# A change to a kernel

A Trainium2 kernel in Tile. Each change is traced through the code before it is run; then its result is given, and at the end why.

## The inputs

From the reference program:

~~~python
D_MODEL = 1024
BATCH = 1
SEQ = 256
DEPTH = 2
D_MIX = D_MODEL
SB_HEAD_DIM = 64
SB_HEADS = (D_MIX // 2) // SB_HEAD_DIM
SB_WIDTH = SB_HEADS * SB_HEAD_DIM
SB_BLOCK = 128
GLA_HEADS = 4
GLA_DV = (D_MIX // 2) // GLA_HEADS
GLA_DK = GLA_DV // 2
GLA_K_WIDTH = GLA_HEADS * GLA_DK
GLA_V_WIDTH = GLA_HEADS * GLA_DV
GLA_RANK = 16
GLA_GATE_NORM = 16.0
GLA_CHUNK = 64
D_IN_PROJ = 3 * SB_WIDTH + 2 * GLA_K_WIDTH + 2 * GLA_V_WIDTH + GLA_RANK
N_GROUPS = 4
EXPERTS_PER_GROUP = 8
TOP_K_IN_GROUP = 2
D_EXPERT = 256
N_MOD = 6
EPS = 1e-6
GRID_W = 64
ROPE_THETA = 10000.0
NEG_INF = -1e30
Q_BLOCK = 128
MLA_HEADS = 4
MLA_Q_RANK = 192
MLA_KV_RANK = 128
MLA_NOPE_DIM = 64
MLA_ROPE_DIM = 32
MLA_V_DIM = 64
DIFF_HEADS = 4
DIFF_QK_DIM = 32
DIFF_V_DIM = 64
SWA_Q_HEADS = 4
SWA_KV_HEADS = 2
SWA_GROUP = SWA_Q_HEADS // SWA_KV_HEADS
SWA_HEAD_DIM = 64
WINDOW = 128
SWA_BLOCK = 128
NA_HEADS = 4
NA_HEAD_DIM = 64
NA_ROWS_MAX = 8
NA_COLS = 16
D_FF = 4 * D_MODEL
def setup_inputs(seed=0):
    out = dict(first_inputs(seed))
    for name, value in second_inputs(seed + 1).items():
        if name != "x":
            out[name + "_2"] = value
    return out
def setup_inputs(seed=0):
    import zlib
    import numpy as np
    out = dict(_drawn_inputs(seed))
    spreads = {}
    factors = {'norm_mix': 2.989,
     'b_gk': 2.969,
     'q_gain': 8.0,
     'k_gain': 5.098,
     'gla_gain': 5.491,
     'b_router_grp': 24.198,
     'b_router_exp': 17.467,
     'mla_q_norm_g_2': 13.916,
     'diff_lambda_k1_2': 2.923,
     'diff_lambda_q2_2': 4.029,
     'diff_lambda_k2_2': 8.0,
     'diff_subln_g_2': 8.728,
     'swa_sinks_2': 8.0,
     'norm_ffn': 5.751,
     'mla_kv_norm_g_2': 3.412,
     'na_rpb_2': 4.207,
     'out_g_mla_2': 6.679,
     'out_g_swa_2': 5.666,
     'out_g_na_2': 6.193,
     'norm2_g_2': 3.384}
    for name, (base, spread) in spreads.items():
        noise = np.random.default_rng([zlib.crc32(name.encode()), seed]).standard_normal(out[name].shape)
        drawn = base * np.exp(spread * noise) if base else spread * noise
        out[name] = __import__('jax').numpy.asarray(drawn.astype(out[name].dtype))
    for name, factor in factors.items():
        out[name] = (out[name] * factor).astype(out[name].dtype)
    return out
~~~

## The kernel

This version passes the check below. Parts that the changes do not touch are left out, as marked.

~~~python
import itertools
import math
from contextlib import ExitStack
import numpy as np
import concourse.bass as bass
from concourse import mybir
F32 = mybir.dt.float32
F32R = mybir.dt.float32r
I32 = mybir.dt.int32
AF = mybir.ActivationFunctionType
ALU = mybir.AluOpType
AX = mybir.AxisListType
PSUM = bass.MemoryType.PSUM
P = 128
S = 256
D = 1024
KT = D // P
# ... lines 18 to 24 stand in the diff
CST = {}
def _cst_layout():
    col = 0
    for name, n in (
        ("ident", 128), ("tri16", 128), ("strict", 128), ("ones", 128), ("iota", 32), ("desc4", 4), ("desc8", 8),
# ... lines 30 to 32 left out
        ("rows", 128),
    ):
        CST[name] = (col, n)
# ... lines 36 to 38 left out
CST_1, CST_2 = CST["end"][0], CST["end2"][0]
SM = {}
def _sm_layout():
    col = 0
    for name, n in (
        ("nm", 8), ("nf", 8), ("qg", 1), ("kg", 1), ("gg", 1), ("rb", 36), ("n1", 8), ("n2", 8),
# ... lines 45 to 51 left out
class Kern:
# ... lines 53 to 56 left out
        self.wp = pool("wp", NSTREAM)
        self.n = 0
        self.pin = False
# ... lines 60 to 65 left out
    def ps(self, tag="tr"):
        return self.pp.tile([P, 512], F32, tag="p_" + tag, name=self.name("p_" + tag), bufs=self.nb[tag])
    def pd(self):
        return self.ps("d")
    def tl(self, pool, shape, tag, dt=F32, bufs=None):
        kw = {} if bufs is None else {"bufs": bufs}
        return pool.tile(shape, dt, tag=tag, name=self.name(tag), **kw)
    def c(self, name):
        a, n = CST[name]
        if a >= CST_1:
            return self.cst2[:, a - CST_1 : a - CST_1 + n]
        return self.cst[:, a : a + n]
    def s(self, l, name, i=None, n=1):
        a, w = SM[name]
        a += l * N_SM
        if i is None:
            return self.sm[:, a : a + w]
        return self.sm[:, a + i : a + i + n]
    def mm(self, out, lhsT, rhs, start, stop, skip=False):
        self.keep(self.nc.tensor.matmul(out, lhsT, rhs, start=start, stop=stop, skip_group_check=skip))
    def tr(self, out, in_, n=P):
# ... lines 87 to 90 left out
    def all(self, gen):
        for _ in gen:
            pass
        return self.got
    def plan(self, items):
        self.items, self.sent, self.ready, self.held = items, 0, [], {}
        self.free = [self.wp] * NSTREAM
    def more(self, pool):
        self.wx = pool
        self.free += [pool] * NMORE
    def pump(self):
        while self.sent < len(self.items) and self.free:
            src, shape, last = self.items[self.sent]
# ... lines 104 to 117 left out
    def next(self):
        self.pump()
        w, pool = self.ready.pop(0)
        self.held[id(w)] = (w, pool)
        return w
# ... lines 123 to 125 left out
    def rstd(self, ss, n, div, pool, rows=P):
# ... lines 127 to 131 left out
        nc.scalar.activation(y, y, AF.Exp, scale=-0.5)
# ... lines 133 to 138 left out
    def x_sq(self, t, h, pool, bufs=None):
        junk = self.tl(pool, [P, 512], "b2", bufs=bufs)
        self.nc.scalar.activation(junk, self.x[:, t, h * 512 : (h + 1) * 512], AF.Square, accum_out=self.xss[:, t, h : h + 1])
    def x_rstd(self, pool):
        sm = self.tl(pool, [P, 2], "x_sm")
        self.nc.vector.tensor_tensor(sm, self.xss[:, :, 0], self.xss[:, :, 1], op=ALU.add)
        return self.rstd(sm, 2, D, pool)
# ... lines 146 to 172 left out
    def dense_feat(self, w, act, tag="d"):
# ... lines 174 to 176 left out
        for half in range(2):
            o = self.ps(tag)
            for f in range(2):
                c0 = (half * 2 + f) * P
# ... lines 181 to 195 left out
        self.nc.vector.tensor_tensor(lo, src, hi.bitcast(F32), op=ALU.subtract)
    def hilo_ps(self, hi, lo, ps, gain=None):
# ... lines 198 to 206 left out
    def setup(self):
# ... lines 208 to 211 left out
        self.cst = self.tl(self.cp, [P, CST_1], "cst")
# ... lines 213 to 222 left out
        nc.scalar.activation(e, cc, AF.Exp, scale=-1.0)
        nc.vector.tensor_scalar(e, e, 1.0, None, op0=ALU.add)
# ... lines 225 to 227 left out
        nc.vector.tensor_copy(self.crep, e[:, :].unsqueeze(2).to_broadcast([P, KT, 32]))
        self.xss = self.tl(self.cp, [P, 2, 2], "xss")
        self.mod = [self.tl(self.cp, [P, 48], f"mod{l}") for l in range(2)]
        self.gf = self.tl(self.fp, [P, D], "gf")
# ... lines 232 to 234 left out
    def small(self, l, queue):
# ... lines 236 to 239 left out
        queue.dma_start(self.gk, d["gk"][l])
        self.rw = self.tl(self.fp, [P, KT, 36], "rw")
        queue.dma_start(self.rw, d["rw"][l])
    def ada(self, l, b, pool, tag="o", tag2="tr"):
# ... lines 244 to 250 stand in the diff
            for kk in range(2):
                for g in range(4):
                    if nt == 4:
                        k, rhs = 2 * j + kk, w[:, kk, g * 512 : (g + 1) * 512]
                    else:
                        i = 2 * kk + g % 2
# ... lines 257 to 266 stand in the diff
            for j in range(4):
                o, u = pt[:, j * n : (j + 1) * n], rows[:, j * P : (j + 1) * P]
                if n == 4:
                    self.mm(o, u, pick, True, True, True)
                else:
                    self.mm(o, u, pick[:, 0::2], True, False, True)
                    self.mm(o, u, pick[:, 1::2], False, True, True)
            nc.vector.tensor_copy(
                self.mod[l][:, b * 16 : b * 16 + 4 * n].rearrange("p (g j) -> p j g", j=4),
# ... lines 276 to 291 stand in the diff
    def mod_cols(self, l, shift, scale, gain, pool):
        nc = self.nc
        A = self.tl(pool, [P, KT], "modA")
        nc.vector.scalar_tensor_tensor(A, self.mod[l][:, scale * 8 : scale * 8 + 8], 1.0, gain, op0=ALU.add, op1=ALU.mult)
        return A, self.mod[l][:, shift * 8 : shift * 8 + 8]
    def xn(self, pool, xn=None):
        r = self.x_rstd(pool)
        parts = []
        for i in range(4):
            cs = slice(i * S, (i + 1) * S)
            u = xn[:, :, cs] if xn is not None else self.tl(pool, [P, 2, S], "b2x", bufs=4)
            self.nc.vector.tensor_scalar(u[:, 0, :], self.x[:, 0, cs], r[:, 0:1], None, op0=ALU.mult)
            self.nc.scalar.activation(u[:, 1, :], self.x[:, 1, cs], AF.Copy, scale=r[:, 1:2])
            parts.append(u)
        return parts
    def transposed(self, src, k0, tag="tr"):
        ps = self.ps(tag)
        for i in range(2):
            for t in range(2):
                self.tr(ps[:, i * S + t * P : i * S + (t + 1) * P], src[:, t, (k0 + i) * P : (k0 + i + 1) * P])
        return ps
    def modulated(self, xn, A, B, pool, act=None, f32=None, xT=None):
        nc = self.nc
        for k2 in range(KT // 2):
            ps = xT[k2] if xT else self.transposed(xn[k2], 0)
            for i in range(2):
                k = 2 * k2 + i
                src, a, b = ps[:, i * S : (i + 1) * S], A[:, k : k + 1], B[:, k : k + 1]
                if f32 is not None and k % 2:
                    nc.vector.tensor_scalar(f32[:, k, :], src, a, b, op0=ALU.mult, op1=ALU.add)
                elif f32 is not None:
                    nc.scalar.activation(f32[:, k, :], src, AF.Identity, scale=a, bias=b)
                else:
                    t = self.tl(pool, [P, S], "b2")
                    nc.scalar.activation(t, src, AF.Identity, scale=a, bias=b)
                    nc.vector.tensor_copy(act[0][:, k, :], t)
                    nc.vector.tensor_tensor(act[1][:, k, :], t, act[0][:, k, :].bitcast(F32), op=ALU.subtract)
    def logsig(self, y, shape, pool, tag):
        nc = self.nc
        a = self.tl(pool, shape, tag + "a", bufs=1)
        nc.scalar.activation(a, y, AF.Abs)
        nc.scalar.activation(a, a, AF.Exp, scale=-1.0)
# ... lines 334 to 337 left out
    def mixer1(self, l):
        nc, tc = self.nc, self.tc
        with ExitStack() as es:
            self.pin = True
# ... lines 342 to 344 left out
            o1 = es.enter_context(tc.tile_pool(name=f"o1{l}", bufs=1))
            self.banks(es, d=2, z=3, o=1, tr=2)
            if l == 0:
                for t in range(2):
                    for h in range(2):
                        self.x_sq(t, h, wk)
                u = self.tl(wk, [P, 2, 512], "b4", bufs=1)[:, 0, 0:384]
                nc.sync.dma_start(u, self.d["cst"][:, CST_2 : CST_2 + 384])
# ... lines 353 to 367 stand in the diff
                for k in range(KT):
                    self.products(o, w, act, [k], 0, KT - 1, 512)
                    if k < KT - 1:
                        yield
                self.done(w)
                self.got = o
                yield
# ... lines 375 to 394 stand in the diff
                for i in range(2):
                    ps = self.transposed(qn, 2 * i)
                    for pr in range(2):
# ... lines 398 to 404 stand in the diff
                w = self.next()
                o = self.dense_feat(w, act, "z")
                self.done(w)
                gqk = self.tl(gp, [P, 4, S], "gqk")
                for i in range(2):
                    nc.scalar.copy(gqk[:, 2 * i : 2 * i + 2, :], o[i].rearrange("p (a b) -> p a b", b=S))
                lrT = self.low_rank(act, wk)
                g = self.gla(l, gqk, gv, lrT, wk, gp, o1)
                steps(ada, 1)
                next(g)
                q = tok()
# ... lines 416 to 423 stand in the diff
                next(g)
                steps(k, 3)
# ... lines 426 to 437 stand in the diff
            for t in range(2):
                nc.scalar.copy(v[:, t, :], self.got[t])
            ms = [None] * 4
            act_of = lambda i: lambda k, ts: (ms[k][:, i, ts] if k < 4 else mg[i][:, k, ts])
            mix = [act_of(0), act_of(1)]
            ws, y = [], []
            def out(h, ks):
                if len(ws) == h:
                    ws.append(self.next())
                    y.append([self.ps("dz"[h]), self.ps("dz"[h])])
                for k in ks:
                    self.products(y[h], ws[h], mix, [k], 0, 3, 512)
                    yield
            def gate():
                yield from tok()
                gr = self.tl(kp, [P, 2, 512], "gr")
                for t in range(2):
                    ls = self.logsig(self.got[t], [P, 512], wk, "ls")
# ... lines 456 to 461 stand in the diff
                self.gla_out(l, self.on, mg)
                yield from out(0, (4, 5, 6, 7, 2))
            mg = None
            fill = gate()
            head = self.stick(l, qkT, v, ms, wk, kp)
            for n in STICK:
                next(head, None)
                for _ in range(n):
                    next(fill)
            for _ in head:
# ... lines 472 to 482 stand in the diff
                    u = self.tl(wk, [P, 512], "b2")
# ... lines 484 to 489 stand in the diff
        z_, sp_, w_, o_ = {}, {}, {}, {}
        def scores(h):
            hs = slice(64 * (h % 2), 64 * (h % 2) + 64)
            z = z_[h] = self.ps("z")
            q, k = qkT[h // 2][hs, 0, :], qkT[h // 2][hs, 1, :]
# ... lines 495 to 500 left out
            nc.scalar.activation(a, a, AF.Exp, scale=-1.0)
            nc.scalar.activation(a, a, AF.Ln, bias=1.0)
            sp = a
            nc.vector.scalar_tensor_tensor(sp, z[:, :384], 0.0, a, op0=ALU.max, op1=ALU.add)
# ... lines 505 to 509 left out
        def sums(h):
            z = z_[h]
            sh, sl = sp_.pop(h)
            for part in (sh, sl):
                self.mm(z[:, 0:S], self.ntri, part[:, 0:S], False, False, True)
                self.mm(z[:, P:S], self.nones, part[:, S:384], False, False, True)
                self.mm(z[:, S:384], self.ntri, part[:, S:384], False, part is sl, True)
            w = w_[h] = self.tl(kp, [P, 384], "s_a", bufs=3)
            nc.scalar.activation(w, z[:, :384], AF.Exp)
        def values(h):
            hs = slice(64 * (h % 2), 64 * (h % 2) + 64)
            w = w_.pop(h)
            if h % 2 == 0:
                o_[0] = self.ps("o")
            o = o_[0]
            self.mm(o[hs, 0:S], v[:, 0, h * 64 : h * 64 + 64], w[:, 0:S], True, False, True)
            self.mm(o[hs, P:S], v[:, 1, h * 64 : h * 64 + 64], w[:, S:384], False, True, True)
            if h % 2:
                m = self.tl(wk, [P, 2, S], "b2x", F32R, bufs=4)
                self.hilo_ps(m[:, 0, :], m[:, 1, :], o[:, :S])
                ms[h // 2] = m
# ... lines 531 to 541 stand in the diff
        for i, (kk, a) in enumerate((kk, a) for kk in range(2) for a in act):
            for g in range(4):
                k = 2 * g + kk
                self.mm(po[32 * g : 32 * g + 32, :S], self.lw[:, k, :], a[:, k, :].bitcast(F32), i == 0, i == 3)
# ... lines 546 to 548 left out
    def gla(self, l, gqk, gv, lrT, wk, gp, o1):
# ... lines 550 to 553 left out
        lg = self.logsig(y, [P, 512], wk, "ls")
        yield
        b = self.ps()
        for f in range(2):
            for t in range(2):
                self.mm(b[:, f * S + t * P : f * S + (t + 1) * P], lg[:, t * S + f * P : t * S + (f + 1) * P],
# ... lines 560 to 562 left out
        bl = self.tl(o1, [P, 8], "g_bl")
# ... lines 564 to 566 left out
        nc.vector.tensor_tensor(kd.rearrange("p (n c) -> p n c", c=64), bl.unsqueeze(2).to_broadcast([P, 8, 64]), b3,
# ... lines 568 to 574 left out
        nc.scalar.activation(enb, b, AF.Exp, scale=-1.0)
# ... lines 576 to 586 left out
        for par in range(2):
            p = self.ps("z")
            for f in range(2):
                for t in range(2):
                    ts = slice(t * P, (t + 1) * P)
                    hs = slice(64 * par, 64 * par + 64)
# ... lines 593 to 609 left out
        for n, src in ((1, kv[1][:, 0:S]), (2, kv[0][:, S:512])):
# ... lines 611 to 615 left out
        for par in range(2):
            for f in range(2):
                h = 2 * f + par
                hs = slice(64 * par, 64 * par + 64)
                for t in range(2):
                    cs = slice((f * 2 + t) * P, (f * 2 + t + 1) * P)
                    self.mm(op[par][:, cs], sc[:, par, f * 2 + t, :], gv[:, t, h * P : (h + 1) * P], True, False, True)
                    for half in range(2):
                        n = 2 * t + half
                        if n:
                            self.mm(op[par][64 * half : 64 * half + 64, cs], qd[hs, f, n * 64 : n * 64 + 64],
                                    st[hs, n - 1, f, :], False, n in (1, 3), True)
        on = self.tl(o1, [P, 2, 512], "g_on")
        ss = self.tl(o1, [P, 8], "g_ss")
        for par in range(2):
            sq = self.tl(wk, [P, 512], "b2")
            nc.scalar.activation(sq, op[par], AF.Square)
            nc.vector.tensor_reduce(ss[:, par * 4 : par * 4 + 4], sq.rearrange("p (a b) -> p a b", b=P), axis=AX.X, op=ALU.add)
            nc.scalar.copy(on[:, par, :], op[par])
        self.on, self.r_on = on, self.rstd(ss, 8, P, o1)
        yield
    def gla_gated(self, l, on, r, gr):
        nc = self.nc
        for par in range(2):
            u = on[:, par, :].rearrange("p (a b) -> p a b", b=P)
            nc.vector.tensor_tensor(u, u, r[:, par * 4 : par * 4 + 4].unsqueeze(2).to_broadcast([P, 4, P]), op=ALU.mult)
# ... lines 642 to 645 left out
    def gla_out(self, l, on, mix):
        for f in range(2):
            ps = self.ps()
            for par in range(2):
                for t in range(2):
                    self.tr(ps[:, par * S + t * P : par * S + (t + 1) * P], on[:, par, (2 * f + t) * P : (2 * f + t + 1) * P])
# ... lines 652 to 743 stand in the diff
            nc.vector.tensor_reduce(cnt, pr[:, 64:96], axis=AX.X, op=ALU.max)
            cnti = self.tl(big, [1, 1], "cnti", I32)
            nc.vector.tensor_copy(cnti, cnt[0:1, :])
            over = self.tl(big, [P, 2, 32], "over")
# ... lines 748 to 753 stand in the diff
                xg = self.tl(wk, [P, KT, P], "xg")
                qs = slice(q * P, (q + 1) * P)
                for k4 in range(2):
                    ps = self.ps("d")
                    for i in range(4):
                        ks = slice((4 * k4 + i) * P, (4 * k4 + i + 1) * P)
                        for t in range(2):
                            self.mm(ps[:, i * P : (i + 1) * P], xn[:, t, ks], pm[:, t, qs], t == 0, t == 1)
                    for i in range(4):
                        k = 4 * k4 + i
                        src = ps[:, i * P : (i + 1) * P]
                        if i % 2:
                            nc.scalar.activation(xg[:, k, :], src, AF.Identity, scale=A[:, k : k + 1], bias=B[:, k : k + 1])
                        else:
                            nc.vector.tensor_scalar(xg[:, k, :], src, A[:, k : k + 1], B[:, k : k + 1], op0=ALU.mult, op1=ALU.add)
                return xg
            def weights(q):
                pc = self.tl(wk, [P, 2, P], "pc")
                for t in range(2):
                    nc.gpsimd.tensor_tensor(pc[:, t, :].rearrange("p (e r) -> p e r", r=CAP),
                                            pm[:, t, q * P : (q + 1) * P].rearrange("p (e r) -> p e r", r=CAP),
                                            comb[:, t, 4 * q : 4 * q + 4].unsqueeze(2).to_broadcast([P, 4, CAP]), op=ALU.mult)
                ps = self.ps("d")
                for t in range(2):
                    self.tr(ps[:, t * P : (t + 1) * P], pc[:, t, :])
                pct = self.tl(wk, [P, S], "pct")
                nc.vector.tensor_copy(pct, ps[:, :S])
# ... lines 781 to 786 stand in the diff
                    w = self.next()
                    for kk in range(2):
                        k = 2 * j + kk
                        for e in range(4):
                            self.mm(pg[32 * e : 32 * e + 32, :], xg[:, k, 32 * e : 32 * e + 32], w[:, e, kk, :],
# ... lines 792 to 797 left out
                nc.scalar.activation(sg, pg[:, 0:256], AF.Silu)
# ... lines 799 to 801 left out
                nc.vector.tensor_tensor(hh, sg, pg[:, 256:512], op=ALU.mult)
                pt = self.ps("d")
                for f in range(2):
                    self.tr(pt[:, f * P : (f + 1) * P], hh[:, f * P : (f + 1) * P])
# ... lines 806 to 808 left out
                for f in range(2):
                    w = self.next()
# ... lines 811 to 815 left out
                ys = self.tl(wk, [P, D], "e_y")
                for h in range(2):
                    hs = slice(h * 512, (h + 1) * 512)
                    nc.vector.tensor_tensor(ys[:, hs], pd[h], gf[:, hs], op=ALU.mult)
                for h in range(2):
                    for t in range(2):
                        self.mm(y[t * 2 + h], pct[:, t * P : (t + 1) * P], ys[:, h * 512 : (h + 1) * 512], q == 0, q == 7)
                if q == 3:
# ... lines 824 to 837 stand in the diff
            for t in range(2):
                nc.vector.tensor_copy(ov[:, t, :], over[:, t, bass.ds(q * 4, 4)])
            for e in range(4):
                es = slice(e * 1024, (e + 1) * 1024)
                for t in range(2):
                    pg = self.ps("g")
                    for j in range(4):
                        w = self.tl(big, [P, 2, 512], "o_w")
                        nc.sync.dma_start(w, wm[l, bass.ds(q, 1), j, :, es].rearrange("a p (k n) -> p (a k) n", n=512))
                        for kk in range(2):
                            k = 2 * j + kk
                            self.mm(pg, hT[:, k, t * P : (t + 1) * P], w[:, kk, :], k == 0, k == KT - 1)
                    sg = self.tl(wk, [P, 256], "e_s")
                    nc.scalar.activation(sg, pg[:, 0:256], AF.Silu)
                    hh = self.tl(wk, [P, 256], "e_h")
                    nc.vector.scalar_tensor_tensor(hh, sg, ov[:, t, e : e + 1], pg[:, 256:512], op0=ALU.mult, op1=ALU.mult)
                    pt = self.ps("d")
                    for f in range(2):
                        self.tr(pt[:, f * P : (f + 1) * P], hh[:, f * P : (f + 1) * P])
                    ht = self.tl(wk, [P, 2, P], "e_t")
                    nc.vector.tensor_copy(ht, pt[:, :S].rearrange("p (f b) -> p f b", b=P))
                    pd = [self.ps("d"), self.ps("d")]
                    for f in range(2):
                        w = self.tl(big, [P, 2, 512], "o_w")
                        nc.sync.dma_start(w, wm[l, bass.ds(q, 1), 4 + f, :, es].rearrange("a p (k n) -> p (a k) n", n=512))
                        for h in range(2):
                            self.mm(pd[h], ht[:, f, :], w[:, h, :], f == 0, f == 1)
                    for h in range(2):
                        hs = slice(h * 512, (h + 1) * 512)
                        u = self.tl(wk, [P, 512], "e_u")
                        nc.vector.tensor_tensor(u, pd[h], gf[:, hs], op=ALU.mult)
                        nc.vector.tensor_tensor(self.x[:, t, hs], self.x[:, t, hs], u, op=ALU.add)
# ... lines 870 to 872 left out
        for k2 in range(KT // 2):
# ... lines 874 to 887 left out
        nc.vector.tensor_tensor(dst, src, cos.unsqueeze(1).to_broadcast([P, heads, dim]), op=ALU.mult)
        nc.vector.tensor_tensor(dst, dst, u, op=ALU.add)
    def softmax(self, src, scale, nm, sm, wk, sink=None):
# ... lines 891 to 904 left out
        ps = self.ps("sc")
# ... lines 906 to 910 left out
        ps = self.ps()
# ... lines 912 to 928 left out
        ps = self.transposed(on, 0)
        for i in range(2):
            self.hilo_ps(mix[0][:, 2 * m + i, :], mix[1][:, 2 * m + i, :], ps[:, i * S : (i + 1) * S], gains[i])
    def mixer_out(self, ov, sm, wk):
# ... lines 933 to 935 left out
        on = self.tl(wk, [P, 2, S], "on")
# ... lines 937 to 939 left out
        sq = self.tl(wk, [P, 512], "b2", bufs=3)
# ... lines 941 to 946 left out
    def mixer2(self, l):
        nc, tc, d = self.nc, self.tc, self.d
        with ExitStack() as es:
# ... lines 950 to 953 left out
            o1 = es.enter_context(tc.tile_pool(name=f"oq{l}", bufs=1))
# ... lines 955 to 974 left out
            A = self.tl(o1, [P, 2, 352], "mA")
# ... lines 976 to 992 left out
            pa, pb = self.ps("tr"), self.ps("ov")
# ... lines 994 to 1003 left out
            qk = self.tl(o1, [P, 2, 8, 96], "tin")
# ... lines 1005 to 1010 left out
                pk = self.ps(("tr", "ov")[t])
# ... lines 1012 to 1029 left out
            for j in (0, 2, 1, 3):
                ps = self.ps(("tr", "sc", "ov", "sc")[j])
# ... lines 1032 to 1034 left out
                src = ps[:96, :].rearrange("p (a b) -> p a b", b=S)
# ... lines 1036 to 1119 left out
            def diff_out(ov):
                r0 = self.tl(wk, [P, 2, 4], "mo_r")
                nc.vector.reciprocal(r0, st[1][1])
                sq = self.tl(wk, [P, 512], "b2", bufs=3)
# ... lines 1124 to 1153 left out
            for i in range(n + LC):
# ... lines 1155 to 1165 left out
                if 0 <= j < n:
# ... lines 1167 to 1169 left out
                    v, c0 = mixers[m][1](h)
# ... lines 1171 to 1188 left out
    def ffn2(self, l):
        nc, tc = self.nc, self.tc
        with ExitStack() as es:
# ... lines 1192 to 1201 left out
            def down(c, u):
                w = self.next()
                for half in range(2):
                    uh, ul = u[half]
                    for f in range(2):
# ... lines 1207 to 1209 left out
                        for t in range(2):
                            ts = slice(f * S + t * P, f * S + (t + 1) * P)
                            for h in range(2):
                                hs = slice(h * 512, (h + 1) * 512)
# ... lines 1214 to 1236 left out
            for h in range(2):
                for t in range(2):
                    xs = self.x[:, t, h * 512 : (h + 1) * 512]
                    nc.vector.scalar_tensor_tensor(xs, y[t * 2 + h], r2[:, t : t + 1], xs, op0=ALU.mult, op1=ALU.add)
                    self.x_sq(t, h, wk)
    def final(self):
        nc, tc = self.nc, self.tc
        with tc.tile_pool(name="fin", bufs=2) as wk:
            g = self.tl(wk, [P, D], "fg")
            nc.scalar.dma_start(g, self.d["fg"].to_broadcast([P, D]))
            r = self.x_rstd(wk)
            o = self.out.rearrange("(t p) f -> p t f", p=P)
            for t in range(2):
                y = self.tl(wk, [P, D], "fo")
# ... lines 1251 to 1254 left out
    def stream(self, d):
        items = []
        def ada(l, b):
            c0, n = ((0, 2048), (2048, 2048), (4096, 1024), (5120, 1024))[b]
            m = 4096 // n
            return [(d["w_ada"][l, j * m * P : (j + 1) * m * P, c0 : c0 + n].rearrange("(k p) n -> p k n", p=P), (m, n))
                    for j in range(KT // m)]
        for l in range(2):
# ... lines 1263 to 1269 stand in the diff
            for j in range(2):
                items.append((d["wo"][l, j].rearrange("p (k n) -> p k n", n=512), (KT, 512)))
            items += ada(l, 3) + (ada(1, 0) if l == 0 else [])
            for q in range(8):
                for j in range(6):
                    src = d["wmoe"][l, q, j]
                    if j < 4:
                        items.append((src.rearrange("p (e k n) -> p e k n", k=2, n=512), (4, 2, 512)))
                    else:
                        items.append((src.rearrange("p (e n) -> p e n", n=D), (4, D)))
        first = len(items)
        for l in range(2):
            items.append((d["wm"][l].rearrange("p (k n) -> p k n", n=352), (KT, 352)))
            for j in range(4):
                items.append((d["w2"][l, j].rearrange("p (k n) -> p k n", n=512), (KT, 512)))
            for j in range(2):
                items.append((d["wo2"][l, j].rearrange("p (k n) -> p k n", n=512), (KT, 512)))
            up = lambda j: items.append((d["wu"][l, j].rearrange("p (k n) -> p k n", n=512), (KT, 512)))
            dn = lambda j: items.append((d["wd"][l, j].rearrange("p (k n) -> p k n", n=D), (4, D)))
            for j in range(8):
                up(j)
                if j:
                    dn(j - 1)
            dn(7)
        return [(src, shape, i >= first) for i, (src, shape) in enumerate(items)]
    def run(self):
        self.plan(self.stream(self.d))
        first = ExitStack()
        self.more(first.enter_context(self.tc.tile_pool(name="wx", bufs=NMORE)))
        self.fp = first.enter_context(self.tc.tile_pool(name="fp", bufs=1))
        self.setup()
        steps = [("mix0", lambda: self.mixer1(0)), ("moe0", lambda: self.moe(0)),
# ... lines 1302 to 1313 left out
def _constants():
# ... lines 1315 to 1340 left out
    m1 = np.where(i[None, :] >= i[:, None], 0.0, NEG)
# ... lines 1342 to 1382 left out
def layout(a):
# ... lines 1384 to 1408 left out
    for l in range(2):
        gu = np.concatenate([a["w_gate"][l], a["w_up"][l]], axis=-1).reshape(8, 4, 4, 2, P, 512)
        wm[l, :, :4] = gu.transpose(0, 2, 4, 1, 3, 5).reshape(8, 4, P, 4096)
        dn = a["w_down"][l].reshape(8, 4, 2, P, D)
# ... lines 1413 to 1415 left out
    b0, c0, d0 = 352, 1120, 1632
# ... lines 1417 to 1453 left out
~~~

## The check

Each version is built for the chip and then run in the instruction-level simulator with its race detector on. The run must end, and the outputs must be finite and agree with the reference within bounds. A version can fail by a data race, a semaphore race, a deadlock, NaN or inf, wrong values, a read of memory that it has not written, or a refusal by the build. The simulator fills memory that was never written with NaN and refuses most reads of bytes that still belong to an earlier tile. Tile gives a tile its slot at its first write; tiles of one tag take their slots in the order in which the code first writes them, while other ready work may be reordered; a deadlock over slots is found when the kernel is built.

## Change 1, to the kernel above

~~~diff
--- before.py
+++ after.py
@@ -18,7 +18,7 @@
 EPS = 1e-6
 CAP = 32
 NEG = -1e30
-STICK = (2, 2, 2, 2, 0, 1, 1, 1, 1)
+STICK = (1,) * 18
 FILLS = (1, 1, 1, 1, 1, 1, 1, 1, 1, 1, 0, 1, 0, 0, 0, 1, 0, 0, 0, 1)
 NSTREAM = 3
 NMORE = 4
@@ -244,7 +244,7 @@
         nc = self.nc
         nt = 4 if b < 2 else 2
         ps = self.ps(tag)
-        rows = self.tl(pool, [P, 512], "brow", bufs=1)
+        rows = self.tl(pool, [P, 512], "brow3" if b == 3 else "brow", bufs=1)
         nc.scalar.dma_start(rows, self.d["brow"][l, b])
         for j in range(nt):
             w = self.next()
@@ -257,10 +257,19 @@
                         k, rhs = 4 * j + i, w[:, i, (g // 2) * 512 : (g // 2 + 1) * 512]
                     self.mm(ps[32 * g : 32 * g + 32, :], self.crep[:, k, :], rhs, j == 0 and kk == 0, j == nt - 1 and kk == 1)
             self.done(w)
-            if j < nt - 1:
-                yield
-        nc.vector.tensor_tensor(rows, ps, rows, op=ALU.add)
-        if b < 3:
+            if j == nt - 1 and b < 3:
+                nc.vector.tensor_tensor(rows, ps, rows, op=ALU.add)
+            elif j == nt - 1:
+                u = self.tl(pool, [P, 512], "acc")
+                nc.scalar.copy(u, ps)
+            yield
+        if b == 3:
+            pick = self.tl(pool, [P, P], "rows")
+            c0, n = CST["rows"]
+            nc.scalar.dma_start(pick, self.d["cst"][:, c0 : c0 + n])
+            nc.vector.tensor_tensor(rows, u, rows, op=ALU.add)
+            self.gate(rows, [slice(0, 64), slice(64, 128)], pick, self.gf, "d")
+        else:
             pt = self.ps(tag2)
             pick = self.c("ident").rearrange("p (g r) -> p g r", r=32)[:, :, 0]
             n = nt
@@ -276,16 +285,11 @@
                 pt[:, : 4 * n].rearrange("p (j g) -> p j g", g=n),
             )
         if b == 1:
-            self.gm = self.gate(rows, [slice(0, 1), slice(32, 33)], self.c("ones"), self.tl(pool, [P, D], "gate"))
-        if b == 3:
-            pick = self.tl(pool, [P, P], "rows")
-            c0, n = CST["rows"]
-            nc.scalar.dma_start(pick, self.d["cst"][:, c0 : c0 + n])
-            self.gate(rows, [slice(0, 64), slice(64, 128)], pick, self.gf)
+            self.gm = self.gate(rows, [slice(0, 1), slice(32, 33)], self.c("ones"), self.tl(pool, [P, D], "gate"), "tr")
         yield
-    def gate(self, rows, parts, pick, dst):
+    def gate(self, rows, parts, pick, dst, tag):
         for h, rs in enumerate(parts):
-            pg = self.ps()
+            pg = self.ps(tag)
             self.mm(pg, pick[rs, :], rows[rs, :], True, True)
             self.nc.scalar.copy(dst[:, h * 512 : (h + 1) * 512], pg)
         return dst
@@ -353,15 +357,17 @@
                 nc.vector.tensor_copy(self.cstr[:, 0:384], u)
                 nc.vector.tensor_copy(self.identr, self.c("ident"))
             xn = self.xn(wk)
+            ada = itertools.chain(self.ada(l, 1, o1), self.ada(l, 2, o1, "tr"))
             xT = None
             if l == 0:
                 xT = [self.transposed(xn[k2], 0, ("tr", "z")[k2 % 2]) for k2 in range(KT // 2)]
                 for _ in self.ada(0, 0, o1, "o", "d"):
                     pass
+            else:
+                next(ada)
             A, B = self.mod_cols(l, 0, 1, self.s(l, "nm"), o1)
             act = self.acts(ap)
             self.modulated(xn, A, B, wk, act, xT=xT)
-            ada = itertools.chain(self.ada(l, 1, o1), self.ada(l, 2, o1))
             def tok():
                 w = self.next()
                 o = [self.pd(), self.pd()]
@@ -375,20 +381,19 @@
             def steps(gen, n):
                 for _ in range(n):
                     next(gen)
-            def qk(j):
+            def qk():
                 qn = self.tl(wk, [P, 2, 512], "b4", bufs=1)
                 ss = self.tl(wk, [P, 16], "qk_ss")
                 for t in range(2):
+                    nc.scalar.copy(qn[:, t, :], self.got[t])
+                for t in range(2):
                     sq = self.tl(wk, [P, 512], "b2")
-                    nc.scalar.activation(sq, self.got[t], AF.Square)
+                    nc.scalar.activation(sq, qn[:, t, :], AF.Square)
                     nc.vector.tensor_reduce(ss[:, t * 8 : t * 8 + 8], sq.rearrange("p (h e) -> p h e", e=64),
                                             axis=AX.X, op=ALU.add)
                 r = self.rstd(ss, 16, 64, wk)
-                for t in range(2):
-                    nc.vector.tensor_tensor(
-                        qn[:, t, :].rearrange("p (h e) -> p h e", e=64),
-                        self.got[t].rearrange("p (h e) -> p h e", e=64),
-                        r[:, t * 8 : t * 8 + 8].unsqueeze(2).to_broadcast([P, 8, 64]), op=ALU.mult)
+                u = qn.rearrange("p t (h e) -> p (t h) e", e=64)
+                nc.vector.tensor_tensor(u, u, r.unsqueeze(2).to_broadcast([P, 16, 64]), op=ALU.mult)
                 return qn
             def qk_T(j, qn):
                 gain = self.qg8[:, l : l + 1] if j == 0 else self.s(l, "kg")
@@ -398,7 +403,7 @@
                         nc.scalar.activation(qkT[2 * i + pr][:, j, :], ps[:, pr * S : (pr + 1) * S], AF.Copy, scale=gain)
             with tc.tile_pool(name=f"gp{l}", bufs=1) as gp:
                 o = self.all(tok())
-                steps(ada, 1)
+                steps(ada, 1 - l)
                 gv = self.tl(gp, [P, 2, 512], "gv")
                 for t in range(2):
                     nc.scalar.copy(gv[:, t, :], o[t])
@@ -416,8 +421,8 @@
                 steps(q, 3)
                 next(g)
                 steps(q, 5)
-                qn = qk(0)
-                steps(ada, 2)
+                qn = qk()
+                steps(ada, 1)
                 next(g)
                 k = tok()
                 steps(k, 1)
@@ -426,12 +431,15 @@
                 next(g)
                 qkT = [self.tl(wk, [P, 2, S], "b2x", bufs=4) for _ in range(4)]
                 qk_T(0, qn)
-                steps(k, 4)
-                qn = qk(1)
-                steps(ada, 2)
+                steps(k, 2)
+                steps(ada, 1)
+                steps(k, 2)
+                qn = qk()
             kp = es.enter_context(tc.tile_pool(name=f"kp{l}", bufs=1))
             v_ = tok()
-            steps(v_, 6)
+            steps(v_, 3)
+            steps(ada, 1)
+            steps(v_, 3)
             qk_T(1, qn)
             steps(v_, 2)
             v = self.tl(kp, [P, 2, 512], "v")
@@ -456,6 +464,7 @@
                     nc.scalar.activation(ls, ls, AF.Exp)
                     nc.vector.tensor_tensor(gr[:, t, :], ls, self.got[t], op=ALU.mult)
                 self.gla_gated(l, self.on, self.r_on, gr)
+                yield from ada
                 yield from out(0, (0, 1))
                 nonlocal mg
                 mg = self.acts(ap)
@@ -472,11 +481,7 @@
                 pass
             for _ in fill:
                 pass
-            for _ in out(1, (0, 4, 5, 6, 7, 1, 2)):
-                pass
-            for h in range(2):
-                for _ in out(h, (3,)):
-                    pass
+            def residual(h):
                 self.done(ws[h])
                 hs = slice(h * 512, (h + 1) * 512)
                 for t in range(2):
@@ -484,6 +489,11 @@
                     nc.vector.tensor_tensor(u, y[h][t], self.gm[:, hs], op=ALU.mult)
                     nc.vector.tensor_tensor(self.x[:, t, hs], self.x[:, t, hs], u, op=ALU.add)
                     self.x_sq(t, h, wk)
+            self.all(out(1, (0, 4, 5, 6, 7)))
+            self.all(out(0, (3,)))
+            residual(0)
+            self.all(out(1, (1, 2, 3)))
+            residual(1)
             self.pin = False
     def stick(self, l, qkT, v, ms, wk, kp):
         nc = self.nc
@@ -531,11 +541,12 @@
         for i in range(10):
             if i < 8:
                 scores(i)
-            if i > 1:
-                values(i - 2)
             yield
             if 0 < i < 9:
                 sums(i - 1)
+            yield
+            if i > 1:
+                values(i - 2)
     def low_rank(self, act, wk):
         nc = self.nc
         po = self.ps()
@@ -652,92 +663,116 @@
             ks = slice(4 + 2 * f, 6 + 2 * f)
             self.hilo_ps(mix[0][:, ks, :].rearrange("p a b -> p (a b)"),
                          mix[1][:, ks, :].rearrange("p a b -> p (a b)"), ps, self.s(l, "gg"))
-    def first_max(self, src, n, desc, pool, tag):
+    def first_max(self, src, shape, desc, pool, tag):
         nc = self.nc
-        m = self.tl(pool, [P, 2], tag + "m")
+        lead = shape[1:-1]
+        up = lambda u: u.unsqueeze(len(shape) - 1).to_broadcast(shape)
+        d = self.c(desc).unsqueeze(1)
+        d = (d if len(lead) == 1 else d.unsqueeze(1)).to_broadcast(shape)
+        m = self.tl(pool, [P] + lead, tag + "m")
         nc.vector.tensor_reduce(m, src, axis=AX.X, op=ALU.max)
-        oh = self.tl(pool, [P, 2, n], tag + "o")
-        nc.vector.tensor_tensor(oh, src, m.unsqueeze(2).to_broadcast([P, 2, n]), op=ALU.is_equal)
-        nc.vector.tensor_tensor(oh, oh, desc.unsqueeze(1).to_broadcast([P, 2, n]), op=ALU.mult)
-        i = self.tl(pool, [P, 2], tag + "i")
+        oh = self.tl(pool, shape, tag + "o")
+        nc.vector.tensor_tensor(oh, src, up(m), op=ALU.is_equal)
+        nc.vector.tensor_tensor(oh, oh, d, op=ALU.mult)
+        i = self.tl(pool, [P] + lead, tag + "i")
         nc.vector.tensor_reduce(i, oh, axis=AX.X, op=ALU.max)
-        nc.vector.tensor_tensor(oh, oh, i.unsqueeze(2).to_broadcast([P, 2, n]), op=ALU.is_equal)
+        nc.vector.tensor_tensor(oh, oh, up(i), op=ALU.is_equal)
         return m, oh
     def moe(self, l):
         nc, tc = self.nc, self.tc
         with ExitStack() as es:
+            self.pin = True
             big = es.enter_context(tc.tile_pool(name=f"mb{l}", bufs=1))
             wk = es.enter_context(tc.tile_pool(name=f"mw{l}", bufs=2))
             route = ExitStack()
             self.banks(route, d=4, tr=4)
             A, B = self.mod_cols(l, 3, 4, self.s(l, "nf"), big)
             gf = self.gf
-            xn = self.tl(big, [P, 2, D], "xn")
-            parts = self.xn(wk, xn)
+            gate = self.ada(l, 3, big, "d")
+            more = self.ada(1, 0, big, "d") if l == 0 else iter(())
+            pb = self.ps("d")
+            for k in range(KT):
+                self.mm(pb[0:1, 0:36], B[:, k : k + 1], self.rw[:, k, :], k == 0, k == KT - 1, True)
+            bw = self.tl(big, [1, 36], "bw")
+            nc.vector.tensor_copy(bw, pb[0:1, 0:36])
+            next(gate)
+            self.mm(pb[:, 64:100], self.c("ones")[0:1, :], bw, True, True, True)
+            lb = self.tl(big, [P, 36], "lb")
+            nc.vector.tensor_tensor(lb, pb[:, 64:100], self.s(l, "rb"), op=ALU.add)
+            if l == 0:
+                next(gate)
             hT = self.tl(big, [P, KT, S], "hT")
-            self.modulated(parts, A, B, wk, None, hT)
-            pl = self.ps()
+            for k2 in range(KT // 2):
+                ps = self.transposed(self.x, 2 * k2)
+                for i in range(2):
+                    k = 2 * k2 + i
+                    src, a = ps[:, i * S : (i + 1) * S], A[:, k : k + 1]
+                    if i:
+                        nc.vector.tensor_scalar(hT[:, k, :], src, a, None, op0=ALU.mult)
+                    else:
+                        nc.scalar.activation(hT[:, k, :], src, AF.Copy, scale=a)
+            next(more, None)
+            pl = self.ps("d")
             for t in range(2):
                 for k in range(KT):
                     self.mm(pl[:, t * 64 : t * 64 + 36], hT[:, k, t * P : (t + 1) * P], self.rw[:, k, :], k == 0, k == KT - 1, True)
+            r = self.x_rstd(wk)
+            xn = self.tl(big, [P, 2, D], "xn")
             lg = self.tl(big, [P, 2, 36], "lg")
-            nc.vector.tensor_tensor(lg, pl[:, :P].rearrange("p (t e) -> p t e", e=64)[:, :, 0:36],
-                                    self.s(l, "rb").unsqueeze(1).to_broadcast([P, 2, 36]), op=ALU.add)
+            for t in range(2):
+                nc.vector.scalar_tensor_tensor(lg[:, t, :], pl[:, t * 64 : t * 64 + 36], r[:, t : t + 1], lb, op0=ALU.mult, op1=ALU.add)
+            if l:
+                next(gate)
+            for _ in range(3):
+                next(more, None)
             gl = lg[:, :, 0:4]
             el = lg[:, :, 4:36].rearrange("p t (g e) -> p t g e", e=8)
-            gmx, goh = self.first_max(gl, 4, self.c("desc4"), big, "f1")
-            sel4 = self.tl(big, [P, 2, 4, 8], "sel4")
-            nc.vector.tensor_tensor(sel4, el, goh.unsqueeze(3).to_broadcast([P, 2, 4, 8]), op=ALU.mult)
-            sel = self.tl(big, [P, 2, 8], "sel")
-            nc.vector.tensor_reduce(sel, sel4.rearrange("p t g e -> p t e g"), axis=AX.X, op=ALU.add)
-            m1, oh1 = self.first_max(sel, 8, self.c("desc8"), big, "f2")
-            s2 = self.tl(big, [P, 2, 8], "s2")
-            nc.vector.scalar_tensor_tensor(s2, oh1, -3e38, sel, op0=ALU.mult, op1=ALU.add)
-            m2, oh2 = self.first_max(s2, 8, self.c("desc8"), big, "f3")
-            oh = self.tl(big, [P, 2, 8], "oh")
-            nc.vector.tensor_tensor(oh, oh1, oh2, op=ALU.add)
+            E = [P, 2, 4, 8]
+            m1, oh1 = self.first_max(el, E, "desc8", big, "f2")
+            gmx, goh = self.first_max(gl, [P, 2, 4], "desc4", big, "f1")
+            s2 = self.tl(big, E, "s2")
+            nc.vector.scalar_tensor_tensor(s2, oh1, -3e38, el, op0=ALU.mult, op1=ALU.add)
+            m2, oh2 = self.first_max(s2, E, "desc8", big, "f3")
             msk = self.tl(big, [P, 2, 32], "msk")
-            g4 = [goh[:, t, :].unsqueeze(2).to_broadcast([P, 4, 8]) for t in range(2)]
-            for t in range(2):
-                nc.vector.tensor_tensor(msk[:, t, :].rearrange("p (g e) -> p g e", e=8), g4[t],
-                                        oh[:, t, :].unsqueeze(1).to_broadcast([P, 4, 8]), op=ALU.mult)
-            for part in [(l, 3)] + ([(1, 0)] if l == 0 else []):
-                for _ in self.ada(*part, big, "d"):
-                    pass
-            pr = self.ps()
+            m4 = msk.rearrange("p t (g e) -> p t g e", e=8)
+            nc.vector.tensor_tensor(m4, oh1, oh2, op=ALU.add)
+            nc.vector.tensor_tensor(m4, m4, goh.unsqueeze(3).to_broadcast(E), op=ALU.mult)
+            pr = self.ps("d")
             self.mm(pr[:, 0:32], self.c("strict"), msk[:, 0, :], True, True)
             self.mm(pr[:, 32:64], self.c("ones"), msk[:, 0, :], True, False)
             self.mm(pr[:, 32:64], self.c("strict"), msk[:, 1, :], False, True)
+            for t in range(2):
+                for h in range(2):
+                    hs = slice(h * 512, (h + 1) * 512)
+                    nc.scalar.activation(xn[:, t, hs], self.x[:, t, hs], AF.Copy, scale=r[:, t : t + 1])
             rk = self.tl(big, [P, 2, 32], "rk")
             nc.vector.tensor_scalar(rk, msk, -1024.0, 1024.0, op0=ALU.mult, op1=ALU.add)
             nc.vector.tensor_tensor(rk, rk, pr[:, 0:64].rearrange("p (t e) -> p t e", e=32), op=ALU.add)
             pm = self.tl(big, [P, 2, 32 * CAP], "pm")
-            for e0 in range(0, 32, 8):
+            def places(e0):
                 for t in range(2):
                     nc.vector.tensor_tensor(pm[:, t, e0 * CAP : (e0 + 8) * CAP].rearrange("p (e r) -> p e r", r=CAP),
                                             self.c("iota").unsqueeze(1).to_broadcast([P, 8, CAP]),
                                             rk[:, t, e0 : e0 + 8].unsqueeze(2).to_broadcast([P, 8, CAP]), op=ALU.is_equal)
+            places(0)
             ge = self.tl(big, [P, 2, 4], "ge")
             nc.vector.tensor_tensor(ge, gl, gmx.unsqueeze(2).to_broadcast([P, 2, 4]), op=ALU.subtract)
             nc.scalar.activation(ge, ge, AF.Exp)
             gs = self.tl(big, [P, 2], "gs")
             nc.vector.tensor_reduce(gs, ge, axis=AX.X, op=ALU.add)
-            e2 = self.tl(big, [P, 2], "e2")
+            e2 = self.tl(big, [P, 2, 4], "e2")
             nc.vector.tensor_tensor(e2, m2, m1, op=ALU.subtract)
             nc.scalar.activation(e2, e2, AF.Exp)
-            dn = self.tl(big, [P, 2], "dn")
-            nc.vector.scalar_tensor_tensor(dn, e2, 1.0, gs, op0=ALU.add, op1=ALU.mult)
+            dn = self.tl(big, [P, 2, 4], "dn")
+            nc.vector.scalar_tensor_tensor(dn, e2, 1.0, gs.unsqueeze(2).to_broadcast([P, 2, 4]), op0=ALU.add, op1=ALU.mult)
             nc.vector.reciprocal(dn, dn)
+            nc.vector.tensor_tensor(dn, dn, goh, op=ALU.mult)
             nc.vector.tensor_tensor(e2, e2, dn, op=ALU.mult)
-            cb = self.tl(big, [P, 2, 8], "cb")
-            nc.vector.tensor_tensor(cb, oh1, dn.unsqueeze(2).to_broadcast([P, 2, 8]), op=ALU.mult)
-            cb2 = self.tl(big, [P, 2, 8], "cb2")
-            nc.vector.tensor_tensor(cb2, oh2, e2.unsqueeze(2).to_broadcast([P, 2, 8]), op=ALU.mult)
-            nc.vector.tensor_tensor(cb, cb, cb2, op=ALU.add)
             comb = self.tl(big, [P, 2, 32], "comb")
-            for t in range(2):
-                nc.vector.tensor_tensor(comb[:, t, :].rearrange("p (g e) -> p g e", e=8), g4[t],
-                                        cb[:, t, :].unsqueeze(1).to_broadcast([P, 4, 8]), op=ALU.mult)
+            c4 = comb.rearrange("p t (g e) -> p t g e", e=8)
+            nc.vector.tensor_tensor(c4, oh1, dn.unsqueeze(3).to_broadcast(E), op=ALU.mult)
+            nc.vector.tensor_tensor(s2, oh2, e2.unsqueeze(3).to_broadcast(E), op=ALU.mult)
+            nc.vector.tensor_tensor(c4, c4, s2, op=ALU.add)
             self.mm(pr[:, 64:96], self.c("ones"), msk[:, 0, :], True, False)
             self.mm(pr[:, 64:96], self.c("ones"), msk[:, 1, :], False, True)
             cnt = self.tl(big, [P, 1], "cnt")
@@ -748,6 +783,8 @@
             nc.vector.scalar_tensor_tensor(over, rk, float(CAP) - 0.5, comb, op0=ALU.is_gt, op1=ALU.mult)
             if l == 0:
                 self.small(1, nc.scalar)
+            for _ in more:
+                pass
             route.close()
             self.banks(es, y=4, g=1, d=3)
             def gather(q):
@@ -781,6 +818,11 @@
                 return pct
             y = [self.ps("y") for _ in range(4)]
             xg = gather(0)
+            for _ in gate:
+                pass
+            for e0 in (8, 16, 24):
+                places(e0)
+            self.pin = False
             for q in range(8):
                 pg = self.ps("g")
                 for j in range(4):
@@ -824,14 +866,20 @@
                     v = nc.values_load(cnti[0:1, 0:1], min_val=0, max_val=S,
                                        skip_runtime_bounds_check_because="a count of the 256 tokens")
                     with tc.If(v > CAP):
-                        self.overflow(l, hT, over, gf, wk, big)
+                        self.overflow(l, hT, xn, A, B, over, gf, wk, big)
             for h in range(2):
                 for t in range(2):
                     xs = self.x[:, t, h * 512 : (h + 1) * 512]
                     nc.vector.tensor_tensor(xs, y[t * 2 + h], xs, op=ALU.add)
                     self.x_sq(t, h, wk)
-    def overflow(self, l, hT, over, gf, wk, big):
+    def overflow(self, l, hT, xn, A, B, over, gf, wk, big):
         nc, tc = self.nc, self.tc
+        for k2 in range(KT // 2):
+            ps = self.transposed(xn, 2 * k2, "d")
+            for i in range(2):
+                k = 2 * k2 + i
+                nc.vector.tensor_scalar(hT[:, k, :], ps[:, i * S : (i + 1) * S], A[:, k : k + 1], B[:, k : k + 1],
+                                        op0=ALU.mult, op1=ALU.add)
         wm = self.d["wmoe"]
         with tc.For_i(0, 8, 1) as q:
             ov = self.tl(big, [P, 2, 4], "o_ov")
@@ -1263,7 +1311,10 @@
             if l == 0:
                 items += ada(0, 0)
             more = ada(l, 1) + ada(l, 2)
-            for j, n in ((4, 1), (3, 1), (0, 2), (1, 2), (2, 0), (5, 0)):
+            if l:
+                items += more[:1]
+                more = more[1:]
+            for j, n in ((4, 1 - l), (3, 1), (0, 1), (1, 1), (2, 0), (5, 2)):
                 items.append((d["wi"][l, j].rearrange("p (k n) -> p k n", n=512), (KT, 512)))
                 items += more[:n]
                 more = more[n:]
~~~

### Trace

1. The diff, hunk by hunk.
 - `STICK` becomes 18 ones.
 - `ada`: `brow3` tag for b=3, a yield after every weight, an `acc` copy, and the b=3 tail split off. `gate` gains a PSUM tag.
 - `mixer1`: chain built earlier, part 2 on bank tag `tr`, one early `next(ada)` for l=1.
 - `qk`: copies `got` into `qn` (`b4`), then scales in place.
 - `steps(ada, ...)` redistributed; `yield from ada` in local `gate`; `residual`, with new `out` order.
 - `stick`: second yield, `values` after `sums`.
 - `first_max` takes a shape; the router works on raw `x` and scales by `r` afterwards; `pb`, `bw`, `lb`, `acc` are new; `pin` set; `places` split.
 - `overflow` rebuilds `hT`. `stream` reordered.

2. Does the weight order match consumption? `ada(l,1)` has 4 items and `ada(l,2)` has 2. Stream for l=0: wi4, a, wi3, a, wi0, a, wi1, a, wi2, wi5, a, a. Code: `tok` wi4; `steps(ada, 1 - l)` = 1; `dense_feat` wi3; `steps(ada, 1)`; q = wi0; `steps(ada, 1)`; k = wi1 with one ada step after its 1+3+2 steps; v_ = wi2. The ada step inside v_ is the fifth `next`, the tail of part 1, which takes no weight. Then wi5 and `yield from ada` with two items. For l=1 the item moved to the front meets the early `next(ada)`, and `1 - l` is 0. Both layers agree; 6 items are spent in each.

3. `ada` yields 4+1 for part 1 and 2+1 for part 2, 8 in all. Five are spent before `gate`, leaving 3. Fill yields: 8 (tok) + 3 + 2 + 5 = 18. `STICK` calls `next(fill)` 18 times, so no StopIteration.

4. Is `ms[k]` set before `out` subscripts it? `None[...]` would stop the build. Head next number 2i+1 runs `values(i-3)` and then `scores(i)`, so `values(h)` runs in call 2h+7: `ms[0]` in call 9, `ms[1]` in 13, `ms[2]` in 17, `ms[3]` in 21. Fill: tok takes 1-8, ada 9-11, k=0 in 12, k=1 in 13, k=4..7 in 14-17, k=2 in 18. `next(head, None)` precedes `next(fill)` in each trip, so 13 against 13 holds. k=3 and `out(1, ...)` come after `for _ in head`. `mg` is made in call 14, before k=4.

5. Accumulation order: `out(0)` goes 0,1,4,5,6,7,2,3 and `out(1)` 0,4,5,6,7,1,2,3, both starting at k=0 and stopping at k=3, as the arguments `0, 3` request. `residual(0)` reads the two `d` banks while `out(1)` writes two `z` banks. Different banks cannot collide; both `z` tiles are available after the stick phase.

6. Slots in `stick`: `w` has `bufs=3`. With `values(i-2)` after `sums(i-1)`, w(i-2) and w(i-1) are both live: two of three. `z`: z(i-1) and z(i) live, two of three. `m` in `b2x` (4): the first is written in `values(1)`, after `scores(3)`, and `qkT[0]` is finished after `scores(1)`. No cycle.

7. PSUM `o` (one bank) is held by `ada(l,1)` from its first step to the addition in its fourth, during k. `values(0)` needs it only in head call 7, later. Could `gla` ask for `o` in its steps 3 to 5, when formerly the bank was free? The allocations of `kv` and `op` are left out; no printed line shows them on `o`. This stays open. Part 2 holds one `tr` of two from fill call 9 to 10, where the shown stick lines take only `z` and `o`; then `pt` takes one, and `gla_out` comes later.

8. `qk`: `b4` has one slot; the second `qk()` follows `qk_T(0, qn)`, so the slot can be released. `p (t h) e` merges t step 512 with h step 64, 8 heads: contiguous. `r` column t*8+h matches `ss`. Correct values.

9. Router PSUM, `d=4`: `pb`, gate `ps`, for l=0 the `more` bank, `pl`, `pr`. `pr` is fifth, and `pb` was last read by `lb` earlier. Gate `ps` is copied to `u` before `route.close()` in both layers (l=0 at the second `next(gate)`, l=1 after `lg`). `for _ in more` also precedes the close, so no old bank is read afterwards. The resumed gate uses `"d"` of the new pool with 3 banks.

10. Router values: `pb[0:1, 0:36]` sums B·rw over 8 slabs; `ones[0:1, :]` with `bw` spreads it to 128 partitions. The second start clears written-bits over the bank, but the first group is complete and already copied. `lg = r*(A x · rw) + lb` equals the former logits, since r depends on the token alone. Each Vector instruction there has one PSUM tensor, and the Trainium skill's PSUM page allows at most one.
 `xss` is filled by `x_sq` in `residual` for all four pieces. `mod` columns 24:40 come from parts 1 and 2, both finished inside `fill`.

11. `first_max`: for `[P,2,4,8]`, `unsqueeze(3)` on `[P,2,4]` and `[P,1,1,8]` for `desc8` broadcast properly. Per-group top two, then masked by `goh`, give the same selection. `comb` = oh1·dn + oh2·e2·dn, with dn masked by `goh`. `s2` is reused only after f3 read it. Are three free dims legal? The removed `sel4` line was a `tensor_tensor` with that shape. The `scalar_tensor_tensor` on E is new in this form; the Trainium skill does not give its pattern limit, but `oh1` and `s2` are contiguous and `el` has just two distinct strides, 36 and 1.

12. `places(0)` writes pm columns 0:256; `gather(0)` reads 0:128. The rest is written before the q loop. `xn` is fully written by four activations before `gather(0)`. `gf` is written by the gate tail before the first `ys`. `small(1, ...)` replaces `rw` after both of its reads. `weights` reads `comb`, complete by then.

13. Does `overflow` now read an unmodulated `hT`? It rebuilds all 8 slabs from `xn`, A and B, two per `d` bank, before the loop. The only earlier reader was `pl`. Closed.

14. Space: `big` gains about 4 KiB from `brow3` and `acc`, plus under 2 KiB of small tiles, less the removed ones. The total cannot be formed from the printed lines. How `pin` acts is left out; its span follows program order and closes before the q loop.

15. Forecast: no printed line produces a fault. The riskiest new access is `ms[1]` in fill call 13, closed by `next(head, None)` standing before `next(fill)`. Remaining doubt lies with the unseen banks of `gla` and with space. A pass is expected.

Verdict before the run: it passes the check (chance of passing: 77 in 100).

### Result

The version passed the check.

## Why change 1 passed

A near version deadlocked:

~~~text
DeadlockException: Deadlock detected!
Tile brow_362_1650 (needed by I-1651, InstDMACopy from kernel.py::248) is waiting for a slot of tag 'brow' of pool 'mb0' (bufs=1); all of that tag's slots are held by brow_351_1593.
Tile pc_460_2152 (needed by I-2153, InstTensorTensor from kernel.py::810) is waiting for a slot of tag 'pc' of pool 'mw0' (bufs=2); all of that tag's slots are held by pc_420_1924, pc_440_2038.
Tile w_413_1865 (needed by I-1866, InstDMACopy from kernel.py::115) is waiting for a slot of tag 'w' of pool 'wx' (bufs=4); all of that tag's slots are held by w_341_1552, w_352_1603, w_354_1616, w_363_1660.
[cut]
~~~

From that version to this one:

~~~diff
--- before.py
+++ after.py
@@ -245,5 +245,5 @@
         nt = 4 if b < 2 else 2
         ps = self.ps(tag)
-        rows = self.tl(pool, [P, 512], "brow", bufs=1)
+        rows = self.tl(pool, [P, 512], "brow3" if b == 3 else "brow", bufs=1)
         nc.scalar.dma_start(rows, self.d["brow"][l, b])
         for j in range(nt):
~~~

The likeliest break is the slot of `rows` in layer 0's `moe`. `gate = self.ada(l, 3, big, "d")` and `more = self.ada(1, 0, big, "d")` are now open together, both with tiles in pool `mb0`. The gate's `rows` is last read in its tail, run by `for _ in gate:` after `gather(0)`, while `more` is finished before `route.close()`.

The near version used `"brow"` with `bufs=1` for both. Its message names the wait: brow_362_1650 needs the one slot, held by brow_351_1593. By code order these are `more`'s and the gate's tiles. The cycle likely closes through the program order that `pin` keeps: the tail's matmuls, which are the last to read brow_351, come after `more`'s last matmuls, which read brow_362, and so cannot go ahead of them. The `pc` and `w` waits are likely consequences; the message is cut.

`"brow3" if b == 3 else "brow"` gives each generator its own slot. In the kernel before the change, one `brow` sufficed because the loop over `(l, 3)` and `(1, 0)` ran each part to its end. The rule, that tiles of one tag share `bufs` slots, comes from Tile's behaviour, and the message confirms it. The deadlock is found at build, so no program of the near version reaches a chip.

The trace in hindsight. The forecast was right, but the deciding place was not examined. Step 1 lists the `brow3` tag and step 14 counts it only as space; no step asks which tile holds the `brow` slot while the gate's tail waits. Step 9 checks the bank half of the same overlap, `route.close()` and the old banks, and stops there.

One detail of step 10 is wrong, without harm: part 1 writes its columns of `mod` in its tail, which runs between the `v_` steps, as step 2 says, so only part 2 does its work inside `fill`. 

Step 7 (banks inside `gla`) and step 14 (space, and how `pin` acts) rested on left-out lines, and step 11 on an unstated pattern limit for `scalar_tensor_tensor`. The pass settles those three for the builder and the simulator; on a chip, not run.

To carry over. When a generator's tail is moved behind another generator that takes a tile of the same tag from the same `bufs=1` pool, check whether the first tile's last read must wait for the second to finish, through a program order that `pin` keeps or a PSUM pool reopened between them included.
